# A change to a kernel

A Trainium2 kernel in Tile. Each change is traced through the code before it is run; then its result is given, and at the end why.

## The inputs

From the reference program:

~~~python
D_MODEL = 1024
BATCH = 1
SEQ = 1024
DEPTH = 2
DEC_BATCH = 1
DEC_SEQ = 64
PAST_LEN = 256
CHUNK = 64
N_META = 16
MIX_W = D_MODEL
CONV_W = MIX_W // 4
CONV_K = 3
MLA_HEADS = 8
QK_NOPE = 64
QK_ROPE = 32
V_DIM = 64
MLA_W = MLA_HEADS * V_DIM
Q_LORA = 256
KV_LORA = 128
RWKV_HEAD = 64
RWKV_W = MIX_W - CONV_W - MLA_W
RWKV_HEADS = RWKV_W // RWKV_HEAD
DECAY_LORA = 64
ICLR_LORA = 64
SHIFT_W = 3 * RWKV_W + DECAY_LORA + ICLR_LORA
IN_SPLITS = (CONV_W, CONV_W, CONV_W, CONV_W, Q_LORA, KV_LORA, QK_ROPE, MLA_W, SHIFT_W, RWKV_W)
IN_TOTAL = sum(IN_SPLITS)
IN_OFFSETS = tuple(np.cumsum(IN_SPLITS)[:-1].tolist())
RWKV_OFFSETS = (RWKV_W, 2 * RWKV_W, 3 * RWKV_W, 3 * RWKV_W + DECAY_LORA)
ROPE_BASE = 10000.0
RMS_EPS = 1e-6
GN_EPS = 64e-5
QBLOCK = 128
NEG = -1e30
FAR_CHUNK = 2 ** 30
kernel_name = 'hybrid_conv_mla_rwkv7_stream_step'
~~~

The reference program's inputs, by name, type and shape:

~~~text
x_prompt: float32 [1, 1024, 1024]
x_sample: float32 [1, 64, 1024]
cache_ckv: float32 [2, 1, 256, 128]
cache_krope: float32 [2, 1, 256, 32]
state_conv: float32 [2, 1, 2, 256]
state_shift: float32 [2, 1, 896]
state_wkv: float32 [2, 1, 4, 64, 64]
meta_tokens: float32 [16, 1024]
norm_g: float32 [2, 1024]
w_in: float32 [2, 1024, 3104]
conv_w: float32 [2, 3, 256]
q_norm_g: float32 [2, 256]
w_uq: float32 [2, 256, 768]
kv_norm_g: float32 [2, 128]
w_ukv: float32 [2, 128, 1024]
shift_mu: float32 [2, 896]
decay_w0: float32 [2, 256]
decay_w2: float32 [2, 64, 256]
iclr_a0: float32 [2, 256]
iclr_a2: float32 [2, 64, 256]
key_kk: float32 [2, 256]
key_ka: float32 [2, 256]
bonus_rk: float32 [2, 256]
lnx_w: float32 [2, 256]
lnx_b: float32 [2, 256]
w_out: float32 [2, 1024, 1024]
final_g: float32 [1024]
~~~

## The kernel

This version passes the check below. Parts that the changes do not touch are left out, as marked.

~~~python
from contextlib import ExitStack
import numpy as np
import concourse.bacc as bacc
import concourse.bass as bass
import concourse.tile as tile
from concourse import mybir
from concourse.bass_utils import run_bass_kernel_spmd
F32 = mybir.dt.float32
F32R = mybir.dt.float32r
I32 = mybir.dt.int32
BF16 = mybir.dt.bfloat16
AF = mybir.ActivationFunctionType
ALU = mybir.AluOpType
AX = mybir.AxisListType
DEPTH = 2
D = 1024
KT = 8
SEQ = 1024
NMETA = 16
DEC = 64
PAST = 256
HEADS = 8
NOPE = 64
ROPE = 32
T = DEC + NMETA + SEQ
TP = 1152
PAD0, PAD1 = DEC + NMETA, 128
GN = 384
GROUPS = ((0, 336), (336, 384), (720, 384))
SCALE = (NOPE + ROPE) ** -0.5
RMS_EPS = 1e-6
GN_EPS = 64e-5
BLK = 16
SLOTS = {"x1": (T, 8), "x2": (T, 8), "w": (T, 5), "raw": (1024, 1), "z": (TP, 14), "tp": (TP, 4)}
BANKS = {"sc": 2, "tr": 2, "po": 1, "rw": 2, "rs": 1}
TURNS = ("sc", "tr", "sc", "tr", "po")
NEG = -1e30
PROBS = 8
JOBS = 7
BATCH = 5
LEAN = 0.1
POOL = 100.0
HOLD = 7
HELD = 40
SHARED = (0, 1, 4)
LAST = ((720, 256), (976, 128))
FIRST = 2
ORDER = ("transpose", "outputs", "prepare", "scores")
KR = -1
MIXED = (6, 2, 0, 4, 1, 3, 5)
EARLY = 4
COLUMNS = (*(11 + m for m in MIXED), 18, 19, 0, 1, 2, KR, *range(3, 11), *range(20, 24))
NEVER = 1e9
LEAD = 0.0
NEAR = 0.0
LAZY = -1.3
PACE = 3.4
SIDE = -0.2
CHANGE = 0.2
SOLO = {"sc": ("sc", "rw"), "tr": ("tr",), "fill": ("rs",)}
P_NG, P_QG, P_KVG, P_MU, P_SH, P_A0, P_KK, P_KA, P_RK, P_LW, P_LB, P_CW, P_CS, P_FG, NPAR = (
    0, 8, 10, 11, 18, 25, 27, 29, 31, 33, 35, 37, 43, 47, 55)
C_ID, C_BO, C_TRI, C_TRI0, C_X1, C_X2, C_BLK, NCST = 0, 128, 256, 384, 512, 640, 768, 832
class Engine:
    def __init__(self, meter, name, eng):
        self.meter, self.name, self.eng = meter, name, eng
    def __getattr__(self, op):
        f = getattr(self.eng, op)
        def call(*args, **kw):
            r = f(*args, **kw)
            self.meter.note(self.name, op, args, kw)
            return r
        return call
class Meter:
    def __init__(self, nc):
        self.nc = nc
        self.free = dict.fromkeys(("tensor", "vector", "scalar", "gpsimd", "sync"), 0.0)
        self.seen, self.rings, self.part = {}, {}, (128, 128)
        self.idle = {e: [] for e in self.free}
        for e in self.free:
            setattr(self, e, Engine(self, e, getattr(nc, e)))
    def __getattr__(self, a):
        return getattr(self.nc, a)
    def box(self, x):
        if len(x.ap) < 2 or x.space not in (bass.MemoryType.SB, bass.MemoryType.PSUM):
            return 0, 1, 0, 1
        step = x.ap[0][0] or 1
        f = x.offset % step
        return x.start_partition(), x.start_partition() + x.shape[0], f, f + 1 + sum((n - 1) * d for d, n in x.ap[1:])
    def when(self, x, eng="", write=False):
        a, b, c, d = self.box(x)
        t = 0.0
        for (e, f, g, h), (w, by, r) in self.seen.get(x.name, {}).items():
            if a < f and e < b and c < h and g < d:
                hop = 0.0 if by == eng == "tensor" else 0.25 if eng == "tensor" else 0.07 if by == "tensor" else 0.13
                t = max(t, w + hop, r + hop if write else 0.0)
        return t
    def touch(self, x, eng, t, write):
        m, k = self.seen.setdefault(x.name, {}), self.box(x)
        if write:
            for o in [o for o in m if k[0] <= o[0] and o[1] <= k[1] and k[2] <= o[2] and o[3] <= k[3]]:
                del m[o]
            m[k] = [t, eng, 0.0]
        else:
            e = m.setdefault(k, [0.0, eng, 0.0])
            e[2] = max(e[2], t)
    def note(self, eng, op, args, kw):
        aps = [x for x in args + tuple(kw.values()) if isinstance(x, bass.AP)]
        if not aps:
            return
        outs = [kw["out"] if "out" in kw else args[0]] + ([kw["accum_out"]] if "accum_out" in kw else [])
        ins = [x for x in aps if not any(x is o for o in outs)]
        size = lambda x: int(np.prod(x.shape[1:]))
        n = max(size(x) for x in outs[:1] + ins)
        if eng == "tensor":
            l, r = args[1], args[2]
            p, q = (2, 1) if op == "transpose" else (4, 2) if l.dtype == F32 else (1, 1)
            l, r = (r, l) if op == "transpose" else (l, r)
            cost, late = max(size(r) * p, 2 * size(l) * q) / 2320, 0.0
            if l.dtype == F32 and size(l) <= 64 and op == "matmul":
                cost = 0.02 + size(r) * 2 / 2320
            cost += 0.003
            up = lambda x: 32 if x <= 32 else 64 if x <= 64 else 128
            part = (up(l.shape[0]), up(size(l))) if l.dtype == F32 and op == "matmul" else (128, 128)
            cost += CHANGE if part != self.part else 0.0
            self.part = part
        elif op == "dma_start":
            cost, late = 0.45, 2.0 + size(outs[0]) * outs[0].shape[0] * 4 / 2e5
        else:
            fast = op in ("tensor_copy", "tensor_scalar") and all(x.space == bass.MemoryType.SB for x in aps)
            cost, late = {"vector": 0.1 + n * 0.54e-3 if fast else 0.1 + n * 1.06e-3, "scalar": (0.37 if "accum_out" in kw else 0.18) + n * 0.83e-3,
                          "gpsimd": 0.15 + n * (0.7e-3 if op == "memset" else 2.1e-3 if op == "tensor_tensor" else 3.4e-3)}[eng], 0.0
        t = self.place(eng, max([self.when(x, eng) for x in ins] + [self.when(x, eng, True) for x in outs]), cost)
        for x in ins:
            self.touch(x, eng, t + cost + late, False)
        for x in outs:
            self.touch(x, eng, t + cost + late, True)
    def place(self, eng, t, cost):
        idle = self.idle[eng]
        for i, (a, b) in enumerate(idle):
            s = max(a, t)
            if s + cost <= b:
                idle[i:i + 1] = [x for x in ((a, s), (s + cost, b)) if x[1] - x[0] > 0.05]
                return s
        s = max(t, self.free[eng])
        if s - self.free[eng] > 0.05:
            idle.append((self.free[eng], s))
            del idle[:-40]
        self.free[eng] = s + cost
        return s
    def last(self, name):
        return max((max(w, r) for w, _, r in self.seen.get(name, {}).values()), default=0.0)
    def take(self, tag, tile, bufs):
        ring = self.rings.setdefault(tag, [])
        if len(ring) >= bufs:
            old = min(ring, key=self.last) if tag == "z" else ring[0]
            ring.remove(old)
            self.seen[tile.name] = {(0, 128, 0, 1 << 20): [self.last(old), "", 0.0]}
        ring.append(tile.name)
        return tile
    def room(self, tag, bufs, more=False):
        ring = self.rings.get(tag, [])
        return max(self.last(x) for x in ring[:1 + more]) + 0.25 if len(ring) >= bufs else 0.0
class Net:
    def __init__(self, ctx, tc, nc, I, O, depth):
        self.tc, self.nc, self.I, self.O, self.depth = tc, Meter(nc), I, O, depth
        self.n = 0
        pool = lambda **k: ctx.enter_context(tc.tile_pool(**k))
        self.cp = pool(name="cp", bufs=1)
        self.sp = pool(name="sp", bufs=1)
        self.pp = pool(name="pp", bufs=1, space=bass.MemoryType.PSUM)
    def nm(self, s):
        self.n += 1
        return f"{s}_{self.n}"
    def S(self, tag, s, dt=F32):
        w, bufs = SLOTS[tag]
        return self.nc.take(tag, self.sp.tile([128, w], dt, tag=tag, name=self.nm(s), bufs=bufs), bufs)
    def small(self, s, shape, dt=F32, bufs=1, tag=None):
        return self.nc.take(tag or s, self.sp.tile(shape, dt, tag=tag or s, name=self.nm(s), bufs=bufs), bufs)
    def tmp(self, s, dt=F32):
        return self.nc.take("tmp", self.sp.tile([128, 512], dt, tag="tmp", name=self.nm(s), bufs=4), 4)
    def ps(self, s, tag):
        return self.nc.take(tag, self.pp.tile([128, 512], F32, tag=tag, name=self.nm(s), bufs=BANKS[tag]), BANKS[tag])
    def psp(self, s):
        self.turn = (self.turn + 1) % len(TURNS)
        return self.ps(s, TURNS[self.turn])
    def bank(self, tag):
        if not self.solo:
            return "tr" if tag == "fill" else tag
        x = SOLO.get(tag, (tag,))
        return x[(self.turns.get(tag, -1) + 1) % len(x)]
    def psa(self, s, tag):
        t = self.bank(tag)
        self.turns[tag] = self.turns.get(tag, -1) + 1
        return self.ps(s, t)
    turn, turns, solo, steps, spent = 0, {}, False, 0, 0
    side, inside = [], False
    @property
    def clock(self):
        return self.nc.free["tensor"]
    def due(self, needs):
        t = 0.0
        for x in needs:
            if callable(x):
                t = max(t, 0.0 if x() else NEVER)
            elif isinstance(x, str):
                more, x = x.endswith("+"), x.rstrip("+")
                tag = TURNS[(self.turn + 1) % len(TURNS)] if x == "next" else self.bank(x)
                t = max(t, self.nc.room(tag, BANKS[tag], more))
            else:
                t = max(t, self.nc.when(x, "tensor"))
        return t
    def pump(self):
        if self.inside:
            return
        self.inside, late = True, LAZY if self.steps > self.spent * PACE else SIDE
        while self.side:
            t, q = min(((self.due(q[0]), q) for q in self.side), key=lambda x: x[0])
            if t > self.clock + late:
                break
            self.step(q, self.side)
            self.steps += 1
            late = NEAR
        self.inside = False
        self.solo = not self.side
    def step(self, q, streams):
        try:
            q[0] = next(q[1])
        except StopIteration:
            streams.remove(q)
        return True
# ... lines 232 to 250 left out
    def mm(self, out, lhs, rhs, start, stop, group=True):
        self.nc.tensor.matmul(out, lhs, rhs, start=start, stop=stop, skip_group_check=not group)
        self.pump()
    def tr(self, out, src, ident):
        self.nc.tensor.transpose(out, src, ident)
        self.pump()
    def consts(self):
        nc, I = self.nc, self.I
        self.cst = self.cp.tile([128, NCST], F32, name="cst")
        nc.sync.dma_start(self.cst, I["cst"])
        self.lev = self.cp.tile([128, 2, 64], I32, name="lev")
        nc.sync.dma_start(self.lev, I["lev"])
        self.rot = self.cp.tile([128, T], F32, name="rot")
        nc.sync.dma_start(self.rot, I["rot"])
        self.hide = self.cp.tile([128, 128 + 64 + PAST + PAD0], BF16, name="hide")
        raw = self.S("tp", "hraw")[:, :128 + 64 + PAST + PAD0]
        nc.sync.dma_start(raw, I["hide"])
        nc.gpsimd.tensor_copy(self.hide, raw)
    def c(self, a, n):
        return self.cst[:, a:a + n]
    def params(self, l):
        nc, I = self.nc, self.I
        self.par = self.small("par", [128, NPAR], bufs=2)
        nc.sync.dma_start(self.par, I["par"][l])
        self.na0 = self.small("na0", [128, 2], bufs=2)
        nc.vector.tensor_scalar(self.na0, self.p(P_A0, 2), -1.0, None, op0=ALU.mult)
        self.oka = self.small("oka", [128, 2], bufs=2)
        nc.vector.tensor_scalar(self.oka, self.p(P_KA, 2), -1.0, 1.0, op0=ALU.mult, op1=ALU.add)
    def lora_weights(self, l):
        nc, I = self.nc, self.I
        self.w2 = self.small("w2", [128, 512])
        nc.sync.dma_start(self.w2, I["w2a2"][l])
        self.w0b = self.small("w0b", [128, 256])
        nc.sync.dma_start(self.w0b, I["w0"][l:l + 1, :].to_broadcast([128, 256]))
    def p(self, a, n=1):
        return self.par[:, a:a + n]
    def rsqrt(self, out, ps, scale, eps):
        nc = self.nc
        nc.scalar.activation(out, ps, AF.Ln, scale=scale, bias=eps)
        nc.scalar.activation(out, out, AF.Exp, scale=-0.5)
    def sigmoid(self, out, src, scale=1.0, nbias=None):
        nc = self.nc
        kw = {} if nbias is None else {"bias": nbias}
        nc.scalar.activation(out, src, AF.Exp, scale=-scale, **kw)
        nc.scalar.activation(out, out, AF.Ln, bias=1.0)
        nc.scalar.activation(out, out, AF.Exp, scale=-1.0)
    def halves(self, hi, lo, src):
        nc = self.nc
        nc.scalar.activation(hi, src, AF.Copy)
        nc.vector.tensor_tensor(out=lo, in0=src, in1=hi.bitcast(F32), op=ALU.subtract)
    def rms_inv(self, tiles, width):
        nc = self.nc
        rs = self.S("tp", "rs")
        for a, n in GROUPS:
            ps = self.psp("ssq")
            q = [self.tmp("sq")[:, :n] for _ in tiles]
            for t, x in zip(tiles, q):
                nc.scalar.activation(x, t[:, a:a + n], AF.Square)
            if len(q) > 1:
                nc.vector.tensor_tensor(out=q[0], in0=q[0], in1=q[1], op=ALU.add)
            self.mm(ps[:, :n], self.ones, q[0], start=True, stop=True)
            self.rsqrt(rs[:, a:a + n], ps[:, :n], 1.0 / width, self.eps[:, 0:1])
        return rs
    def sumsq(self, acc, x, k, span):
        nc = self.nc
        a, n = span
        if k == 0:
            nc.scalar.activation(acc[:, a:a + n], x[:, a:a + n], AF.Square)
            return
        t = self.tmp("sqt")
        nc.scalar.activation(t[:, :n], x[:, a:a + n], AF.Square)
        nc.vector.tensor_tensor(out=acc[:, a:a + n], in0=acc[:, a:a + n], in1=t[:, :n], op=ALU.add)
    def inv(self, out, acc, span):
        a, n = span
        ps = self.psp("ssq")
        self.mm(ps[:, :n], self.ones, acc[:, a:a + n], start=True, stop=True)
        self.rsqrt(out[:, a:a + n], ps[:, :n], 1.0 / D, self.eps[:, 0:1])
    def scaled(self, h, x, k, g):
        nc = self.nc
        a, n = GROUPS[g]
        hi, lo = (y[k][:, a:a + n] for y in h)
        nc.scalar.activation(hi, x[:, a:a + n], AF.Copy, scale=self.p(P_NG + k))
        nc.vector.scalar_tensor_tensor(out=lo, in0=x[:, a:a + n], scalar=self.p(P_NG + k), in1=hi.bitcast(F32),
                                       op0=ALU.mult, op1=ALU.subtract)
    def norm(self, out, src, g, b=0, eng=None):
        r = self.rs[:out.shape[0], GROUPS[g][0] + b:GROUPS[g][0] + b + out.shape[1]]
        (eng or self.nc.vector).tensor_tensor(out=out, in0=src, in1=r, op=ALU.mult)
    def columns(self, l):
        nc = self.nc
        raw, split = [], []
        def load(m):
            t = self.S("raw", "wraw")
            if m == KR:
                t = t[:, :KT * 64].rearrange("p (k c) -> p k c", k=KT)
            nc.sync.dma_start(t, self.I["w_kr"][l] if m == KR else self.I["w_in"][l, m])
            raw.append((m, t))
        def halve():
            m, t = raw.pop(0)
            if m == KR:
                w = self.S("w", "wkr", F32R)[:, :KT * 128].rearrange("p (k i c) -> p k i c", k=KT, i=2)
                hi, lo = w[:, :, 0, :], w[:, :, 1, :]
            else:
                w = hi, lo = [self.S("w", x, F32R)[:, :KT * 128] for x in ("whi", "wlo")]
            self.halves(hi, lo, t)
            split.append(w)
# ... lines 356 to 366 left out
    def project(self, w, x, g):
        nc = self.nc
        (wh, wl), (xh, xl) = w, x
        a, n = GROUPS[g]
        ps = self.psp("prj")
        self.spent += 1
        for k in range(KT):
            c = slice(k * 128, (k + 1) * 128)
            self.mm(ps[:, :n], wh[:, c], xh[k][:, a:a + n], start=k == 0, stop=False)
            self.mm(ps[:, :n], wh[:, c], xl[k][:, a:a + n], start=False, stop=False)
            self.mm(ps[:, :n], wl[:, c], xh[k][:, a:a + n], start=False, stop=k == KT - 1)
        return ps
    def silu(self, out, ps, g):
        t = self.tmp("sil")[:, :out.shape[1]]
        self.norm(out, ps, g)
        self.sigmoid(t, out)
        self.nc.gpsimd.tensor_tensor(out=out, in0=out, in1=t, op=ALU.mult)
    def inproj(self, l, h, ms, begin=None, ready=None):
        nc, I, O = self.nc, self.I, self.O
        segs = lambda g: ((0, PAD0, 0), (PAD1, GN, PAD0)) if g == 0 else ((GN * g, GN * g + GN, 0),)
        if begin:
            self.sh = self.small("sh", [128, 7, 2], bufs=1)
        sh = self.sh
        w, xs = {}, {}
        def part(m, g):
            if m not in w:
                w[m], xs[m] = next(self.cols), self.S("tp", "z")
                nc.gpsimd.memset(xs[m][:, PAD0:PAD1], 0.0)
            ps = self.project(w[m], h, g)
            if ready and m == ms[0]:
                ready(g)
            for b, e, s in segs(g):
                self.norm(xs[m][:, b:e], ps[:, s:s + e - b], g, s)
        def shifted(m):
            x, d = xs.pop(m), self.S("tp", "zd")
            nc.vector.tensor_copy(sh[:, m, 0:1], x[:, TP - 1:TP])
            nc.vector.tensor_copy(sh[:, m, 1:2], x[:, DEC - 1:DEC])
            nc.vector.tensor_copy(x[:, PAD1 - 1:PAD1], x[:, PAD0 - 1:PAD0])
            nc.gpsimd.tensor_tensor(out=d[:, 1:TP], in0=x[:, 0:TP - 1], in1=x[:, 1:TP], op=ALU.subtract)
            nc.vector.tensor_tensor(out=d[:, 0:1], in0=self.p(P_SH + m), in1=x[:, 0:1], op=ALU.subtract)
            nc.vector.tensor_scalar(d[:, DEC:DEC + 1], x[:, DEC:DEC + 1], -1.0, None, op0=ALU.mult)
            nc.vector.scalar_tensor_tensor(out=x, in0=d, scalar=self.p(P_MU + m), in1=x, op0=ALU.mult, op1=ALU.add)
            nc.gpsimd.memset(x[:, PAD0:PAD1], 0.0)
            nc.sync.dma_start(self.zd[m], x)
            self.have.add(m)
        first = FIRST if begin else 1
        for q in (ms[:first], *((m,) for m in ms[first:])):
# ... lines 414 to 418 left out
            for m in q:
                shifted(m)
        if len(self.have) == 7:
            nc.sync.dma_start(O["shift"][l], sh)
    def gates(self, l, h, ms):
        nc = self.nc
        for m in ms:
            w = next(self.cols)
            t = self.S("tp", "gate")
            for g, (a, n) in enumerate(GROUPS):
                self.silu(t[:, a:a + n], self.project(w, h, g)[:, :n], g)
                yield
            nc.sync.dma_start(self.gd[m], t[:, :T])
            self.have.add(("gate", m))
    def inproj_rest(self, l, h):
        nc, I, O = self.nc, self.I, self.O
# ... lines 435 to 522 left out
    def key_tiles(self):
        self.kc = self.S("z", "kc", F32R)[:, :4 * PAST].rearrange("p (j i n) -> p j i n", j=2, i=2)
        self.ka = [[self.S("z", "ka", F32R) for _ in range(2)] for _ in range(2)]
    def value_tiles(self):
        vt = [self.S("x1", "v") for _ in range(2)]
        self.nc.gpsimd.memset(vt[1][:, 384:512], 0.0)
        self.v = [vt[b < 4][:, 128 * (b % 4 if b < 4 else b - 4):128 * (b % 4 if b < 4 else b - 4) + 128] for b in range(12)]
        self.vs = lambda b, m: vt[b < 4][:, 128 * (b if b < 4 else b - 4):128 * ((b if b < 4 else b - 4) + m)]
    def attn_shared(self, g):
        nc = self.nc
        for i in range(2):
            for j in range(2):
                if g is None:
                    d, x = self.kc[:, j, i, :], self.krs[0][i]
                else:
                    a, n = GROUPS[g]
                    d, x = self.ka[j][i][:, a:a + n], self.krs[1][i][:, a:a + n]
                nc.scalar.activation(d[64:96], x, AF.Copy)
                nc.vector.tensor_copy(d[96:128], x)
    def attn_load(self, l, pr):
        nc, I = self.nc, self.I
        u = self.small("u", [128, 512], tag=("tri", "lora")[pr % 2])
        w = {"cc": u[:, 0:256], "uk": u[:, 256:384], "uv": u[:, 384:512]}
        nc.sync.dma_start(w["uk"], I["w_uk"][l, :, 128 * pr:128 * (pr + 1)])
        nc.sync.dma_start(w["cc"], I["ckvc"][l])
        nc.sync.dma_start(w["uv"], I["w_uv"][l, :, 128 * pr:128 * (pr + 1)])
        return w
    def attn_load_uq(self, l, pr):
        raw, t = self.S("raw", "uq")[:, 0:512], self.S("w", "uq", F32R)
        self.nc.sync.dma_start(raw, self.I["w_uq"][l, pr])
        self.halves(t[:, 0:512], t[:, 512:1024], raw)
        return t[:, 0:512], t[:, 512:1024]
    def attn_keys(self, w, g):
        a, n = (0, PAST) if g is None else GROUPS[g]
        ps = self.psa("upk", "sc")
        self.mm(ps[:, :n], w["uk"], w["cc"] if g is None else self.ckv[:, a:a + n], start=True, stop=True)
        for j in range(2):
            hi, lo = ((self.kc[0:64, j, i, :] if g is None else self.ka[j][i][0:64, a:a + n]) for i in range(2))
            self.halves(hi, lo, ps[64 * j:64 * j + 64, :n])
    def attn_values(self, w, b, m):
        cc, ckv = w["cc"], self.ckv
        src = [cc[:, 0:128], cc[:, 128:256], ckv[:, 0:PAD0], ckv[:, DEC:PAD0]]
        src += [ckv[:, PAD0 + 128 * j:PAD0 + 128 * (j + 1)] for j in range(8)]
        ps = self.psa("val", "sc")
        n = src[b].shape[1]
        for i in range(m):
            self.mm(ps[:n, 128 * i:128 * (i + 1)], src[b + i], w["uv"], start=True, stop=True)
        self.evict(self.vs(b, m)[:n], ps[:n, :128 * m])
    def evict(self, out, ps):
        nc = self.nc
        if nc.free["scalar"] < nc.free["vector"] + LEAN:
            nc.scalar.activation(out, ps, AF.Copy)
        else:
            nc.vector.tensor_copy(out, ps)
    def cq_tiles(self):
        self.cqs = [self.S("x1", "cqhi", F32R) for _ in range(2)], [self.S("z", "cqlo", F32R) for _ in range(2)]
    def cq_halves(self, g):
        a, n = GROUPS[g]
        for k in range(2):
            self.halves(*(x[k][:, a:a + n] for x in self.cqs), self.cq[k][:, a:a + n])
    def queries(self, w, q0, n):
        nc, (wh, wl), (ch, cl) = self.nc, w["uq"], self.cqs
        if n > 256:
            hi, lo = (self.S("w", "qa", F32R)[:, :2 * n].rearrange("p (j n) -> p j n", j=2) for _ in range(2))
            v = [self.psa("upq", "sc")[:, :n].unsqueeze(1) for _ in range(2)]
        else:
            hi, lo = self.S("w", "qa", F32R)[:, :1024].rearrange("p (i j n) -> i p j n", i=2, j=2)
            ps = self.psa("upq", "sc").rearrange("p (j n) -> p j n", j=2)
            v = [ps[:, j:j + 1] for j in range(2)]
        for j in range(2):
            for k in range(2):
                c, t = slice(128 * (2 * k + j), 128 * (2 * k + j + 1)), slice(q0, q0 + n)
                for i, (a, b) in enumerate(((wh, ch), (wh, cl), (wl, ch))):
                    self.mm(v[j][:, 0, :], a[:, c], b[k][:, t], start=k == i == 0, stop=k == 1 and i == 2)
        for d, h, x in [(ps, hi, lo)] if n <= 256 else [(v[j], hi[:, j:j + 1], lo[:, j:j + 1]) for j in range(2)]:
            j = d.shape[1]
            t = self.tmp("qt")[:, :j * n].rearrange("p (j n) -> p j n", j=j)
            nc.vector.tensor_tensor(out=t, in0=d, in1=self.rot[:, q0:q0 + n].unsqueeze(1).to_broadcast([128, j, n]), op=ALU.mult)
            nc.scalar.activation(h, t, AF.Copy)
            nc.gpsimd.tensor_tensor(out=x, in0=t, in1=h.bitcast(F32), op=ALU.subtract)
        return hi, lo
    def score(self, ps, q, k, start, stop):
        for i, (a, b) in enumerate(((q[0], k[0]), (q[0], k[1]), (q[1], k[0]))):
            self.mm(ps, a, b, start=start and i == 0, stop=stop and i == 2)
    def attention(self, l):
        nc = self.nc
        span = lambda u: (0, PAD0) if u < 0 else (PAD0 + 256 * u, 256)
        units = [(pr, u) for pr in range(4) for u in range(-1, 4)]
        steps = [(pr, u, j) for pr, u in units for j in range(2)]
        at = {x: n for n, x in enumerate(steps)}
        qa, keyed, valued, pt, turned, gates = {}, set(), set(), {}, [], {}
        count = {"scored": 0, "begun": 0, "p": 0, "out": 0, "jobs": 0}
        reached = lambda what, x: (lambda: count[what] >= x)
        def prepare():
            yield (lambda: self.prepped,)
            self.key_tiles()
            w = self.attn_load(l, 0)
            for pr in range(4):
                def query(u):
                    if pr == 0:
                        if u < 3:
                            self.cq_halves(u)
                    yield *w["uq"], *(x[1][:, span(u)[0]:sum(span(u))] for x in self.cqs), "sc"
                    if u:
                        qa[pr, u] = self.queries(w, *span(u))
                    else:
                        q = self.queries(w, 0, 336)
                        qa[pr, -1], qa[pr, 0] = ([x[:, :, b:e] for x in q] for b, e in ((0, PAD0), (PAD0, 336)))
                for g in (None, 0, 1, 2):
                    if pr == 0:
                        self.attn_shared(g)
                    yield reached("scored", at[pr, -1, 0]), w["uk"], w["cc"], "sc"
                    self.attn_keys(w, g)
                    keyed.add((pr, g))
                    if pr and g is None:
                        yield from query(0)
                if pr == 0:
                    yield (lambda: self.projected,)
                    w["uq"] = self.attn_load_uq(l, 0)
                    self.cq_tiles()
                    yield from query(0)
                    self.value_tiles()
                for x in ((0, 2), (2, 1), (3, 1), (4, 4), (8, 4)):
                    yield reached("out", 5 * pr), w["uv"], "sc"
                    self.attn_values(w, *x)
                    valued.add((pr, x[0]))
                self.valued = pr == 3
                for u in (1, 2, 3):
                    yield (reached("begun", at[pr, u - 1, 0]),)
                    yield from query(u)
                    self.halved = self.halved or u == 2
                self.queried = pr == 3
                if pr < 3:
                    yield (reached("begun", at[pr, 3, 0]),)
                    w = self.attn_load(l, pr + 1)
                    w["uq"] = self.attn_load_uq(l, pr + 1)
        def scores():
            for pr, u, j in steps:
                blocks = range(1 if u < 0 else 2)
                yield (lambda: (pr, u) in qa and (pr, max(0, min(2, u))) in keyed and count["p"] + len(blocks) <= PROBS,)
                ka = self.ka[j]
                count["begun"] += 1
                count["p"] += len(blocks)
                st = self.small("st", [128, 16], bufs=4)
                out = []
                for i in blocks:
                    m = PAD0 if u < 0 else 128
                    n = PAST + PAD0 if u < 0 else NMETA + 128 * (2 * u + i + 1)
                    if n > 1024:
                        cuts = [0, NMETA, NMETA + 512, n]
                    else:
                        npc = -(-n // 512)
                        cuts = [n * c // npc for c in range(npc + 1)]
                    npc = len(cuts) - 1
                    q = [x[:, j, 128 * i:128 * i + m] for x in qa[pr, u]]
                    nm, sm, den, mi = (st[:m, a:b] for a, b in ((6 * i, 6 * i + npc), (6 * i + 3, 6 * i + 6), (12 + i, 13 + i), (14 + i, 15 + i)))
                    pcs = []
                    for c, (b, e) in enumerate(zip(cuts, cuts[1:])):
                        tag = "sc" if e - b > NMETA else "tr"
                        if u < 0:
                            yield *q, self.kc[:, j], ka[0][:, 0:PAD0], ka[1][:, 0:PAD0], tag
                        else:
                            yield *q, ka[0][:, DEC + b:DEC + e], ka[1][:, DEC + b:DEC + e], tag
                        ps = self.psa("sc", tag)
                        if u < 0:
                            self.mm(ps[:m, :n], self.hide[:, :m], self.hide[:, 192:192 + n], start=True, stop=False)
                            self.score(ps[:m, 0:PAST], q, [self.kc[:, j, x, :] for x in range(2)], False, False)
                            self.score(ps[:m, PAST:n], q, [x[:, 0:PAD0] for x in ka], False, True)
                        else:
                            last = c == npc - 1
                            self.score(ps[:, :e - b], q, [x[:, DEC + b:DEC + e] for x in ka], True, not last)
                            if last:
                                self.mm(ps[:, e - b - 64:e - b], self.hide[:, 0:128], self.hide[:, 128:192], start=False, stop=True)
                        nc.vector.tensor_reduce(out=nm[:, c:c + 1], in_=ps[:m, :e - b], op=ALU.max, axis=AX.X, negate=True)
                        pcs.append((b, e, ps))
                    if npc == 1:
                        mi, sm = nm, den
                    else:
                        nc.vector.tensor_reduce(out=mi, in_=nm, op=ALU.min, axis=AX.X)
                    p = self.S("x2", "p")[:m]
                    for c, (b, e, ps) in enumerate(pcs):
                        nc.scalar.activation(p[:, b:e], ps[:m, :e - b], AF.Exp, bias=mi, accum_out=sm[:, c:c + 1])
                    if npc > 1:
                        nc.vector.tensor_reduce(out=den, in_=sm[:, :npc], op=ALU.add, axis=AX.X)
                    nc.vector.reciprocal(den, den)
                    if nc.free["gpsimd"] + 1.2e-3 * n + POOL < nc.free["vector"]:
                        nc.gpsimd.tensor_tensor(out=p[:, :n], in0=p[:, :n], in1=den.to_broadcast([m, n]), op=ALU.mult)
                    else:
                        nc.vector.tensor_scalar(p[:, :n], p[:, :n], den, None, op0=ALU.mult)
                    out.append(p[:, :n])
                pt[pr, u, j] = out
                count["scored"] += 1
                self.scored = count["scored"]
        def jobs(u):
            if u < 0:
                n = PAD0
                return [[(0, 128, 0, n, 0, True, False), (1, 128, 2 * n, n, 0, False, False)], [(2, n, 0, n, 0, False, True)]]
            x = [[(3, 128, 0, 256, 0, True, False)]]
            x += [[(4 + k, 128, 0, 256, 0, False, False)] for k in range(2 * u + 1)]
            return x + [[(4 + 2 * u + 1, 128, 0, 128, 128, False, True)]]
        def transpose():
            for pr, u in units:
                yield (reached("scored", at[pr, u, 1] + 1),)
                ps2 = [pt[pr, u, j] for j in range(2)]
                q0, n = span(u)
                gates[pr, u] = self.small("gt", [128, 256], bufs=2)
                nc.sync.dma_start(gates[pr, u][:, :n], self.gd[2 + pr, :, q0:q0 + n])
                for js in jobs(u):
                    key = lambda b: (0, 128, PAST)[b] if u < 0 else 0 if b == 3 else NMETA + 128 * (b - 4)
                    yield lambda: len(turned) - count["jobs"] < JOBS, *ps2[0], *ps2[1], "tr"
                    ps = self.psa("tr", "tr")
                    for b, k, c, m, o, _, _ in js:
                        for j, p in enumerate(ps2):
                            for i, x in enumerate(p):
                                if o <= 128 * i:
                                    w, d = x.shape[0], c + j * m + 128 * i - o
                                    self.tr(ps[:k, d:d + w], x[:, key(b):key(b) + k], self.c(C_ID, w)[:w])
                    k, e = js[0][1], max(x[2] + 2 * x[3] for x in js)
                    t = self.small("pt", [128, 512], bufs=JOBS)[:k, :e]
                    self.evict(t, ps[:k, :e])
                    turned.append(t)
                count["p"] -= len(ps2[0]) + len(ps2[1])
        def outputs():
            for pr, u in units:
                todo, po, seen = jobs(u), None, set()
                while todo:
                    size = -(-len(todo) // -(-len(todo) // BATCH))
                    batch, todo = todo[:size], todo[size:]
                    blocks = [b for js in batch for b, *_ in js]
                    yield (lambda: len(turned) >= count["jobs"] + size and all((pr, 4 * (b // 4) if b > 3 else 0 if b < 2 else b) in valued for b in blocks),)
                    ts = turned[count["jobs"]:count["jobs"] + size]
                    yield *ts, *(self.v[b][:k] for js in batch for b, k, *_ in js), *(() if po else ("po",))
                    po = po or self.ps("po", "po")
                    xs = [(t, *x) for t, js in zip(ts, batch) for x in js][::-1]
                    for i, (t, b, k, c, m, o, _, _) in enumerate(xs):
                        for j in range(2):
                            r = slice(64 * j, 64 * j + 64)
                            self.mm(po[r, o:o + m], self.v[b][:k, r], t[:, c + j * m:c + (j + 1) * m], start=j not in seen,
                                    stop=not todo and i == len(xs) - 1, group=False)
                            seen.add(j)
                    count["jobs"] += size
                q0, n = span(u)
                yo = self.small("yo", [128, 256], bufs=2)
                nc.vector.tensor_tensor(out=yo[:, :n], in0=po[:, :n], in1=gates[pr, u][:, :n], op=ALU.mult)
                nc.sync.dma_start(self.yd[4 + pr, :, q0:q0 + n], yo[:, :n])
                count["out"] += 1
        return [locals()[x]() for x in ORDER]
    def rwkv(self, l):
        parts = [(g, hp) for hp in range(2) for g in range(3)]
        made, begun, done = {}, set(), {}
        def prep():
            for i, p in enumerate(parts):
                if i:
                    yield (lambda: i - 1 in begun,)
                yield (lambda: {6, p[1], 2 + p[1], 4 + p[1]} <= self.have,)
                yield from self.rwkv_prep(l, i, *p)
                made[i] = self.made
            self.prepped = True
        def scan():
            for i, p in enumerate(parts):
                yield (lambda: i in made,)
                begun.add(i)
                yield from self.rwkv_scan(l, i, *p, *made[i])
                done[i] = self.scanned
        def finish():
            for i, p in enumerate(parts):
                yield (lambda: i in done and ("gate", p[1]) in self.have,)
                yield from self.rwkv_finish(l, *p, *done[i])
        return [finish(), scan(), prep()]
    def state_tile(self):
        self.turns_of_state += 1
        return self.states[self.turns_of_state % len(self.states)]
    def rwkv_tag(self, i):
        return "z"
    def rwkv_prep(self, l, i, g, hp):
        nc, I, O = self.nc, self.I, self.O
        tag = self.rwkv_tag(i)
        S = lambda s: self.S(tag, s)
        gc = slice(GN * g, GN * (g + 1))
        room = self.small("lora", [128, 512])
        lora = room[:, :GN]
        nc.sync.dma_start(lora, self.zd[6, :, gc])
        wl = lora[0:64]
        self.sigmoid(wl, wl, 2.0)
        nc.vector.tensor_scalar(wl, wl, 2.0, -1.0, op0=ALU.mult, op1=ALU.add)
        wr = S("wr")
        r, k, v = (wr[:, GN * x:GN * (x + 1)] for x in range(3))
        for x, m in ((k, 2), (r, 0), (v, 4)):
            nc.sync.dma_start(x, self.zd[m + hp, :, gc])
        yield lora, k, "rw"
        rp = lambda s: self.ps(s, "rw")
        hc = slice(128 * hp, 128 * hp + 128)
        wa, wq = S("wa"), S("wq")
        third = lambda w, x: w[:, GN * x:GN * (x + 1)]
        e1, e2, a = (third(wa, x) for x in range(3))
        kk, rn, bb = (third(wq, x) for x in range(3))
        ch = lambda x: x.rearrange("p (c t) -> p c t", t=64)
        pair = lambda x: x.rearrange("p (t c n) -> p t c n", c=2, n=64)
        cs = lambda t, c: slice(128 * t + 64 * c, 128 * t + 64 * c + 64)
        cr = lambda c: slice(64 * c, 64 * c + 64)
        def turned(src, ts=range(3)):
            ps = rp("tm")
            for x, t in enumerate(ts):
                self.tr(ps[:, 128 * x:128 * (x + 1)], src(t), self.c(C_ID, 128))
            return ps[:, :GN].rearrange("p (t f) -> p t f", f=128)
        ps = rp("ldp")
        for t in range(3):
            self.mm(ps[:, 128 * t:128 * (t + 1)], lora[:, 128 * t:128 * (t + 1)], self.w2[:, hc],
                    start=True, stop=True)
        nc.vector.tensor_tensor(out=bb.rearrange("p (t f) -> p t f", f=128),
                                in0=ps[:, :GN].rearrange("p (t f) -> p t f", f=128),
                                in1=self.w0b[:, hc].unsqueeze(1).to_broadcast([128, 3, 128]), op=ALU.add)
        self.sigmoid(bb, bb)
        ps = rp("icl")
        self.mm(ps[:, :GN], self.w2[:, 256 + 128 * hp:384 + 128 * hp], lora, start=True, stop=True)
        nc.scalar.activation(kk, k, AF.Square, scale=self.p(P_KK + hp))
        self.sigmoid(a, ps[:, :GN], nbias=self.na0[:, hp:hp + 1])
        yield kk, "rw"
        ps = rp("kkn")
        self.mm(ps[:, :GN], self.c(C_BO, 128), kk, start=True, stop=True)
        nc.vector.tensor_scalar(rn, ps[:, :GN], 1e-24, None, op0=ALU.max)
        nc.scalar.activation(rn, rn, AF.Ln)
        nc.scalar.activation(rn, rn, AF.Exp, scale=-0.5)
        nc.vector.scalar_tensor_tensor(out=kk, in0=k, scalar=self.p(P_KK + hp), in1=rn, op0=ALU.mult, op1=ALU.mult)
        yield bb, "rw"
        ps = rp("cum")
        for t in range(3):
            tri = self.c(C_TRI0 if g == 0 and t == 0 else C_TRI, 128)
            self.mm(ps[:, 128 * t:128 * (t + 1)], bb[:, 128 * t:128 * (t + 1)], tri, start=True, stop=True)
        nc.scalar.activation(e1, ps[:, :GN], AF.Exp)
        nc.scalar.activation(e2, ps[:, :GN], AF.Exp, scale=-1.0)
        dc = self.small("dc", [128, 6], bufs=2)
        nc.gpsimd.tensor_copy(dc, ch(e1)[:, :, 63])
        wb, wt, wx = S("wb"), S("wt"), S("wx")
        ar = wb.rearrange("p (t s n) -> p t s n", t=3, n=64)
        kb, at = wt[:, 0:768], third(wt, 2).rearrange("p (t f) -> p t f", t=3)
        kb6 = kb.rearrange("p (c f) -> p c f", f=128)
        ks = wx[:, 0:768].rearrange("p (t s n) -> p t s n", t=3, n=64)
        kt, bk = ks[:, :, 0:4:3, :], ks[:, :, 1:3, :]
        yield a, kk, e2
        nc.vector.tensor_tensor(out=rn, in0=kk, in1=a, op=ALU.mult)
        nc.vector.tensor_tensor(out=bk, in0=pair(rn), in1=pair(e2), op=ALU.mult)
        for c in range(2):
            nc.vector.scalar_tensor_tensor(out=ar[:, :, 1 - c, 1:64], in0=pair(kk)[:, :, c, 1:64], scalar=-1.0, in1=pair(e1)[:, :, c, 0:63],
                                           op0=ALU.mult, op1=ALU.mult)
            nc.vector.tensor_scalar(ar[:, :, 1 - c, 0:1], pair(kk)[:, :, c, 0:1], -1.0, None, op0=ALU.mult)
        nc.vector.tensor_tensor(out=ar[:, :, 2:6:3, :], in0=pair(r), in1=pair(e1), op=ALU.mult)
        nc.vector.tensor_scalar(a, a, self.p(P_KA + hp), self.oka[:, hp:hp + 1], op0=ALU.mult, op1=ALU.add)
        nc.vector.tensor_tensor(out=k, in0=k, in1=a, op=ALU.mult)
        nc.vector.tensor_tensor(out=kt, in0=pair(k), in1=pair(e2), op=ALU.mult)
        nc.vector.scalar_tensor_tensor(out=r, in0=r, scalar=self.p(P_RK + hp), in1=k, op0=ALU.mult, op1=ALU.mult)
        yield bk, ar, "rw+"
        wi = wa
        v4 = lambda x, n: x.rearrange("p (j t n) -> p j t n", j=2, n=n)
        X1, X2 = v4(wq[:, 0:768], 128), v4(wx[:, 0:768], 128)
        AV = v4(wq[:, 768:1152], 64)
        A, Tm, Pm = (v4(third(wi, i), 64) for i in range(3))
        quad = [(t, c) for t in range(3) for c in range(2)]
        msk = lambda x, n: self.c(x, n).unsqueeze(1).to_broadcast([128, 3, n])
        arc = lambda t, c, j: ar[cr(j), t, 0:6:5, :] if c else ar[cr(j), t, 1:3, :]
        def chunks(X, lhs, m, swap):
            pj = [rp("x0"), rp("x1")]
            for t, c in quad:
                x = 1 - c if swap else c
                for j in range(2):
                    self.mm(pj[j][cr(x), 128 * t:128 * (t + 1)].rearrange("p (i n) -> p i n", i=2), lhs[cr(j), t, c, :],
                            arc(t, c, j), start=True, stop=True)
            def masked(j):
                p3 = pj[j][:, :GN].rearrange("p (t n) -> p t n", t=3)
                nc.vector.tensor_tensor(out=X[:, j], in0=p3, in1=msk(m, 128), op=ALU.mult)
                if X is X1:
                    nc.scalar.activation(A[:, j], p3[:, :, 0:64], AF.Copy)
            return masked
        self.bursts += 1
        masked = chunks(X1, bk, C_X1, True)
        for j in range(2):
            masked(j)
        dg = self.small("dg", [128, 6, BLK])
        nc.vector.tensor_reduce(out=dg, in_=wq[:, 0:768].rearrange("p (t n) -> p t n", n=128)[:, :, 0:64].rearrange("p t (b k) -> p t k b", k=BLK),
                                op=ALU.add, axis=AX.X)
        scr = nc.dram_tensor(f"tri{l}_{g}_{hp}", (3, 6, 8, BLK, BLK), F32).ap()
        nc.sync.dma_start(scr[0].rearrange("t b r k -> (b r) t k"), dg)
        tri = self.small("tri", [128, 512])[:48].rearrange("p (i r k) -> p i r k", i=2, k=BLK)
        nc.sync.dma_start(tri[:, 0], scr[0].rearrange("t b r k -> (t b) r k"))
        yield kt, "rw"
        for ts in ((0, 1, 2), (3, 4, 5)):
            o = turned(lambda t: wx[:, 128 * t:128 * (t + 1)], ts)
            self.evict(kb[:, 128 * ts[0]:128 * ts[0] + GN].rearrange("p (t f) -> p t f", f=128), o)
        yield r, "rw"
        ps = rp("bon")
        self.mm(ps[:, :GN], self.c(C_BO, 128), r, start=True, stop=True)
        nc.vector.tensor_tensor(out=third(wx, 2), in0=ps[:, :GN], in1=v, op=ALU.mult)
        yield v, "rw"
        uv = wr[:, 0:768]
        uv6 = uv.rearrange("p (c f) -> p c f", f=128)
        o = turned(lambda t: v[:, 128 * t:128 * (t + 1)])
        self.evict(uv.rearrange("p (t c f) -> p t c f", t=3, c=2), o.unsqueeze(2).to_broadcast([128, 3, 2, 128]))
        yield ar, "rw"
        nc.scalar.activation(at, turned(lambda t: wb[:, GN * t:GN * t + 128]), AF.Copy)
        up, tm = tri[:, 0], tri[:, 1]
        flat, room = tri.rearrange("p i r k -> p (i r k)"), room[:48]
        nc.gpsimd.memset(flat[:, 0:BLK * BLK:BLK + 1], 1.0)
        h = BLK // 2
        two = flat[:, 0:2 * (h * BLK + h)].rearrange("p (b x) -> p b x", b=2)[:, :, 0:h * BLK].rearrange("p b (r k) -> p b r k", k=BLK)[:, :, :, 0:h]
        for n in range(1, h - 1):
            o = [48, 2, n, h - 1 - n]
            part = room[:, 0:2 * n * (h - 1 - n)].rearrange("p (b r k) -> p b r k", b=2, r=n)
            nc.vector.tensor_tensor(out=part, in0=two[:, :, :n, n:n + 1].to_broadcast(o), in1=two[:, :, n:n + 1, n + 1:].to_broadcast(o), op=ALU.mult)
            nc.vector.tensor_tensor(out=two[:, :, :n, n + 1:], in0=two[:, :, :n, n + 1:], in1=part, op=ALU.add)
# ... lines 932 to 937 left out
        nc.vector.tensor_copy(tm, up.rearrange("p r k -> p k r"))
        nc.sync.dma_start(scr[1:3].rearrange("x t b r k -> (t b) x r k"), tri)
        dq, dt = dg, self.small("dt", [128, 6, BLK])
        wide = lambda x: x.unsqueeze(2).to_broadcast([128, 6, 4, BLK])
        blk = self.c(C_BLK, 64).rearrange("p (b k) -> p b k", k=BLK).unsqueeze(1).to_broadcast([128, 6, 4, BLK])
        Q = wq[:, 0:768].rearrange("p (t n) -> p t n", n=128)[:, :, 0:64]
# ... lines 944 to 949 left out
        def prod(lhs, rhs, ps, cc=slice(0, 64)):
            o = ps[:, :GN].rearrange("p (t n) -> p t n", n=64)
            for t in range(6):
                for c in range(2):
                    self.mm(o[cr(c), t, cc], lhs[cr(c), t, :], rhs[cr(c), t, cc], start=True, stop=True)
            return o
        def block(dst, r, cc, o):
            rows = lambda c: slice(64 * c + r.start, 64 * c + r.stop)
            nc.scalar.activation(dst[rows(0), :, cc], o[rows(0), :, cc], AF.Copy)
            nc.vector.tensor_copy(dst[rows(1), :, cc], o[rows(1), :, cc])
# ... lines 960 to 1004 left out
    def rwkv_scan(self, l, i, g, hp, dc, wb, kb, uv, wq, wx):
        nc, I, O = self.nc, self.I, self.O
# ... lines 1007 to 1014 left out
        for t, c in quad:
# ... lines 1016 to 1026 left out
            else:
                yield s, "rs"
                sd = self.small("sd", [128, 128])
                nc.scalar.activation(sd, s, AF.Copy, scale=dc[:, ci:ci + 1])
                ps = rp("xp")
# ... lines 1032 to 1062 left out
    def rwkv_finish(self, l, g, hp, ps, wq, wx):
        nc, bon = self.nc, wx[:, 2 * GN:3 * GN]
        y, sq, fm = wq[:, 0:GN], wq[:, GN:2 * GN], wq[:, 2 * GN:3 * GN]
        gs = self.small("gs", [128, 2, 6], bufs=2)
        v6 = lambda x: x.rearrange("p (c n) -> p c n", n=64)
        b6 = lambda i: gs[:, i, :].unsqueeze(2).to_broadcast([128, 6, 64])
# ... lines 1069 to 1092 left out
    def mix(self, main, side, streams, fill):
        self.solo = self.prepped = self.projected = self.valued = self.queried = self.halved = False
        self.scored = self.steps = self.spent = self.bursts = 0
        streams = [[(), q] for q in streams]
        early = streams[ORDER.index("prepare")]
        self.side = [[(), q] for q in side] + [early]
        for _ in main:
            pass
        self.projected, self.spent = True, NEVER
        self.side.remove(early)
        self.race(streams, fill)
        assert not self.side
    def half_weight(self, l, m, i):
        raw, t = self.S("raw", "wraw")[:, 0:512], self.S("w", "wo", F32R)
        hi, lo = t[:, 0:512], t[:, 512:1024]
        self.nc.sync.dma_start(raw, self.I["w_out"][l, m, :, 512 * i:512 * (i + 1)])
        self.halves(hi, lo, raw)
        return hi, lo
    def outproj_first(self, l, xres):
# ... lines 1112 to 1123 left out
        def load(m):
            if m:
                ws[m] = self.half_weight(l, m, 0)
            self.xn.append(self.S("z", "xn"))
            nc.sync.dma_start(self.xn[m][:, :T], xres[m])
        slot = lambda m: m < 4 or m < 6 and self.halved or m == 6 and self.valued or self.queried
        for m in range(KT):
            if m == len(self.xn):
                yield (lambda: slot(m),)
                load(m)
# ... lines 1134 to 1147 left out
    def outproj(self, l, h):
# ... lines 1149 to 1173 left out
        for ms in ((0, 1, 2), (3,), (4,), (5, 6, 7)):
            for m in ms:
                ws[m] = self.half_weight(l, m, 1)
            for g in range(3):
                for m in ms:
                    for a, n in LAST if g == 2 and m == 7 and not h else (GROUPS[g],):
                        part(m, g, a, n)
                        if len(todo) > len(done):
                            done.append(todo[-1])
                            self.inv(acc, acc, done[-1])
# ... lines 1184 to 1190 left out
    def output(self, x, acc, a, n):
        nc, per = self.nc, min(4, T // n)
        r = acc[:, a:a + n]
        for b in range(0, KT, per):
            ks = range(b, min(b + per, KT))
            out = self.S(("x1", "x2")[b // per % 2], "out")[:, :len(ks) * n].rearrange("p (k n) -> p k n", n=n)
            for k in ks:
                c, o = x[k][:, a:a + n], out[:, k - b, :]
                if k in SHARED:
                    nc.gpsimd.tensor_tensor(out=o, in0=c, in1=r, op=ALU.mult)
                else:
                    nc.vector.scalar_tensor_tensor(out=o, in0=c, scalar=self.p(P_FG + k), in1=r, op0=ALU.mult, op1=ALU.mult)
            nc.sync.dma_start(self.O["y"][b:b + len(ks), :, a:a + n].rearrange("k p n -> p k n"), out)
    def run(self):
        nc, I, O, tc = self.nc, self.I, self.O, self.tc
# ... lines 1206 to 1208 left out
        self.ones = self.cp.tile([128, 128], F32, name="ones")
        nc.vector.memset(self.ones, 1.0)
        self.eps = self.cp.tile([128, 2], F32, name="eps")
        nc.vector.memset(self.eps[:, 0:1], RMS_EPS)
        nc.vector.memset(self.eps[:, 1:2], GN_EPS)
        def load(g):
            a, n = GROUPS[g]
            for k in range(KT):
                nc.sync.dma_start(x[k][:, a:a + n], I["x"][k, :, a:a + n])
# ... lines 1218 to 1224 left out
        self.states, self.turns_of_state = [self.cp.tile([128, 128], F32, name=f"state{i}") for i in range(4)], 0
# ... lines 1226 to 1231 left out
        for l in range(self.depth):
            self.yd = nc.dram_tensor(f"yd{l}", (KT, 128, T), F32).ap()
            self.gd = nc.dram_tensor(f"gd{l}", (6, 128, T), F32).ap()
            self.zd = nc.dram_tensor(f"zd{l}", (7, 128, TP), F32).ap()
            self.rs = self.S("w", "rs")
            def begin(g):
                if l == 0:
                    for k in range(KT):
                        self.scaled(h, x[k], k, g)
                    for k in range(KT):
                        self.sumsq(acc, x[k], k, GROUPS[g])
# ... lines 1243 to 1251 left out
            if not last:
                self.cols = self.columns(l + 1)
                next(self.cols)
                xres = nc.dram_tensor(f"xd{l}", (KT, 128, T), F32).ap()
                for k in range(KT):
                    nc.sync.dma_start(xres[k], x[k][:, :T])
def build(tc, nc, I, O, depth=DEPTH):
    with ExitStack() as ctx:
        Net(ctx, tc, nc, I, O, depth).run()
def constants():
# ... lines 1262 to 1280 left out
    same = (i[:, None] // 64) == (i[None, :] // 64)
    cst[:, C_BO:C_BO + 128] = same
    tri = np.where(same & (i[:, None] <= i[None, :]), -np.exp(-0.5), 0.0)
    cst[:, C_TRI:C_TRI + 128] = tri
    cst[:, C_TRI0:C_TRI0 + 128] = np.where(i[:, None] < PAD0, tri, 0.0)
    n = np.arange(64)
    up, upi = f[:, None] < n[None, :], f[:, None] <= n[None, :]
# ... lines 1288 to 1298 left out
def pack(a):
    g = {k: np.asarray(v) for k, v in a.items()}
    L = DEPTH
    x = np.concatenate([g["x_sample"][0], g["meta_tokens"], g["x_prompt"][0]], 0)
    cw, ql, kvl, rw = 256, 256, 128, 256
# ... lines 1304 to 1309 left out
    def tiles(w, starts, n=128):
        k = w.shape[1] // 128
        w = w.reshape(L, k, 128, w.shape[2])
        out = [w[:, :, :, s:s + n].transpose(0, 2, 1, 3).reshape(L, 128, k * n) for s in starts]
        return np.ascontiguousarray(np.stack(out, 1))
# ... lines 1315 to 1343 left out
OUTS = {"y": (KT, 128, T), "ckv": (DEPTH, 128, T), "kr": (DEPTH, ROPE, T), "conv": (DEPTH, 2, 2, 128, 2),
        "shift": (DEPTH, 128, 7, 2), "wkv": (DEPTH, 2, 2, 128, 64)}
def unpack(r):
    cc = np.ascontiguousarray
    y = r["y"].reshape(D, T).T
    ckv, kr = (r[n].transpose(0, 2, 1)[:, None] for n in ("ckv", "kr"))
    conv = r["conv"].transpose(0, 2, 4, 1, 3).reshape(DEPTH, 2, 2, 256)
    shift = r["shift"].transpose(0, 3, 2, 1).reshape(DEPTH, 2, 896)
    wkv = r["wkv"].reshape(DEPTH, 2, 4, 64, 64).transpose(0, 1, 2, 4, 3)
    return tuple(cc(o) for o in (
        y[PAD0:][None], y[:DEC][None],
        ckv[:, :, DEC:], kr[:, :, DEC:], conv[:, 1][:, None], shift[:, 0][:, None], wkv[:, 0][:, None],
        ckv[:, :, :DEC], kr[:, :, :DEC], conv[:, 0][:, None], shift[:, 1][:, None], wkv[:, 1][:, None]))
def kernel(**inputs):
    arrays = pack(inputs)
    nc = bacc.Bacc("TRN2", target_bir_lowering=False, num_devices=1, dynamic_dma_scratch_size=1024)
    I = {k: nc.dram_tensor(k, v.shape, mybir.dt.from_np(v.dtype), kind="ExternalInput").ap() for k, v in arrays.items()}
    O = {k: nc.dram_tensor("o_" + k, s, F32, kind="ExternalOutput").ap() for k, s in OUTS.items()}
    with tile.TileContext(nc) as tc:
        build(tc, nc, I, O)
    r = run_bass_kernel_spmd(nc, [arrays], core_ids=[0])
    return unpack({k: np.asarray(r.results[0]["o_" + k]) for k in OUTS})
~~~

## The check

Each version is built for the chip and then run in the instruction-level simulator with its race detector on. The run must end, and the outputs must be finite and agree with the reference within bounds. A version can fail by a data race, a semaphore race, a deadlock, NaN or inf, wrong values, a read of memory that it has not written, or a refusal by the build. The simulator fills memory that was never written with NaN and refuses most reads of bytes that still belong to an earlier tile. Tile gives a tile its slot at its first write; tiles of one tag take their slots in the order in which the code first writes them, while other ready work may be reordered; a deadlock over slots is found when the kernel is built. The race detector takes semaphore waits and drains, with what follows from them, as order. Queue order serves between TensorE's matmuls and transposes, except in the row-tile case below; on another engine it does not order a compute instruction's write after an earlier compute instruction's read, whatever the distance. It also counts as data races, when nothing orders them, two engines on one PSUM bank and 32-partition quadrant, reads included; two matmuls from different row tiles of one tiling mode into one bank and quadrant; and two Pool instructions in which different Q7 cores both read or both write the same 16 partitions, the cores being counted from each operand's start partition. A wait on an engine's compute instruction covers its earlier compute instructions. Most reads of SBUF or PSUM bytes last written under another tensor's name are refused, padding included.

## Change 1, to the kernel above

~~~diff
--- before.py
+++ after.py
@@ -36,8 +36,9 @@
 TURNS = ("sc", "tr", "sc", "tr", "po")
 NEG = -1e30
 PROBS = 8
-JOBS = 7
-BATCH = 5
+JOBS = 9
+BATCH = 9
+RING = ("pt",) * 7 + ("tri", "lora")
 LEAN = 0.1
 POOL = 100.0
 HOLD = 7
@@ -738,7 +739,8 @@
                                     w, d = x.shape[0], c + j * m + 128 * i - o
                                     self.tr(ps[:k, d:d + w], x[:, key(b):key(b) + k], self.c(C_ID, w)[:w])
                     k, e = js[0][1], max(x[2] + 2 * x[3] for x in js)
-                    t = self.small("pt", [128, 512], bufs=JOBS)[:k, :e]
+                    tag = RING[len(turned) % JOBS]
+                    t = self.small(tag, [128, 512], bufs=RING.count(tag))[:k, :e]
                     self.evict(t, ps[:k, :e])
                     turned.append(t)
                 count["p"] -= len(ps2[0]) + len(ps2[1])
~~~

### Trace

1. Hunks in order.
 - Constants: `JOBS` 7 to 9, `BATCH` 5 to 9, new `RING` of seven "pt" entries, then "tri", "lora".
 - `transpose`: tile number `len(turned)` takes tag `RING[n % 9]`, shape [128, 512], with 7 bufs for "pt" and 1 each for "tri" and "lora". `JOBS` also gates `len(turned) - count["jobs"] < JOBS`.

2. Shapes and space. "tri" and "lora" tiles are already [128, 512] F32 with one buffer in `rwkv_prep` and `attn_load`. The "pt" ring stays at 7, so there is no SBUF growth. `RING.count(tag)` gives 7, 1, 1, matching the other declarations.

3. Numbering. `jobs(u)` gives 2, 3, 5, 7, 9 tiles for u = -1..3, 26 per head pair. Pair 0: u=-1 holds 0-1, u=0 2-4, u=1 5-9, u=2 10-16, u=3 17-25. "tri" gets 7, 16, 25, 34, 43, ...; "lora" gets 8, 17, 26, 35, 44, ...

4. Does `BATCH = 9` starve the trace? For u=3 `size` is 9, so `outputs` needs 9 turned tiles beyond `count["jobs"]`. The gate lets the ninth in when the difference is 8. Tiles 17-25 can all be traced with jobs = 17, so the generators proceed. Tile 26 must wait for the (0,3) batch.

5. Who else holds "tri" and "lora" then? `attn_load` takes `("tri", "lora")[pr % 2]`: pair 0 tri, 1 lora, 2 tri, 3 lora. Pair 0's weights are last read by `attn_values` (8,4), traced before `query(1)`; tile 7 belongs to u=1, whose scores need `qa[0, 1]`. The old tri contents are finished in trace order. Tile 8 on lora follows the RWKV preparation, closed by `self.prepped` on the printed lines.

6. Pair 1's weights. `yield (reached("begun", at[pr, 3, 0]),)` is begun >= 8, so they load into lora once step (0,2,1) has begun. Tile 17 needs `reached("scored", 10)`, two score steps later. `race` is left out, but the load is due at 0 well before that, so the expected lora order is tile 8, w(1), tile 17.

7. What releases w(1)? Its readers are `attn_keys` for pair 1 and all five `attn_values` of pair 1. The latter yield `reached("out", 5 * pr)`, out >= 5, so they are traced only after the output of (0,3), which reads tile 17. Thus tile 17's first write waits on matmuls that come after its own consumer in the code. In the code's order this is a circle.

8. Can reordering open it? The value matmuls read w["uv"] and `ckv` and write PSUM; they do not read tile 17. Their evictions write `self.v`, allocated once in `value_tiles`, and must follow the (0,3) matmuls that read old v. Those read blocks 3 to 11 in reverse, block 3 with tile 17 last, so group (3,1) cannot be evicted before tile 17 is consumed. The other groups are free of tile 17 if ranges are told apart.

9. PSUM for the last three. `psa("val", "sc")` alternates "sc" and "rw", two banks each. Three consecutive groups go X, Y, X and fit. With a score, key or query piece traced between them, the turns may become X, Y, X, Y, X; the third value group then needs an X bank besides the one that (3,1) holds, and if that one is blocked as well, the cycle closes. `race` decides that interleaving, unseen. If each of v's two tiles is ordered as a whole, (0,2), (2,1) and (3,1) all wait for the matmul that reads tile 17, and with the turns X, Y, X, Y, X group (8,4) needs a third X bank, so it closes too.

10. Correction to step 7: the cycle is not closed by the trace alone; it needs step 9 or a scheduler that does not advance so much later work past tile 17.

11. Repetitions. Pair 2's weights take tri before tile 43, first of (1,3); pair 3's take lora before tile 71 in (2,3). Each waits likewise on values traced after out >= 10 and 15. Two layers give six occasions for the bank pattern to go wrong.

12. Data. If every slot is granted, tile names carry the dependencies: evictions write `[:k, :e]`, and output slices lie within. Ranges are as before, and the test `j not in seen` for group starts is unchanged. No race or stale read follows.

13. Weighing: the riskiest access is tile 17's write to lora while w(1) still awaits readers held behind tile 17's output. Only reordering of the value matmuls into spare banks saves it, and that must succeed six times. A slot deadlock at build is the likelier forecast, with a pass the remaining possibility.

Verdict before the run: it deadlocks (chance of passing: 30 in 100).

### Result

The version deadlocked.

~~~text
DeadlockException: Deadlock detected!
Tile gt_755_5604 (needed by I-5605, InstDMACopy from kernel.py::71) is waiting for a slot of tag 'gt' of pool 'sp' (bufs=2); all of that tag's slots are held by gt_684_5289, gt_717_5427.
Tile lora_714_5420 (needed by I-5421, InstActivation from kernel.py::71) is waiting for a slot of tag 'lora' of pool 'sp' (bufs=1); all of that tag's slots are held by u_699_5353.
Tile tr_747_5557 (needed by I-5558, InstMatmult from kernel.py::71) is waiting for a slot of tag 'tr' of pool 'pp' (bufs=2); all of that tag's slots are held by tr_713_5415, tr_745_5550.
Tile xn_1245_7896 (needed by I-7897, InstDMACopy from kernel.py::71) is waiting for a slot of tag 'z' of pool 'sp' (bufs=14); all of that tag's slots are held by ckv_194_1518, cqlo_600_4921, cqlo_601_4922, ka_574_4738, ka_575_4739, ka_576_4740, ka_577_4741, kc_573_4737, xn_1073_7074, xn_1181_7577, xn_786_5737, xn_789_5744, xn_882_6181, xn_955_6529.
Tile pt_746_5555 (needed by I-5556, InstActivation from kernel.py::71) is waiting for a slot of tag 'pt' of pool 'sp' (bufs=7); all of that tag's slots are held by pt_695_5343, pt_697_5350, pt_727_5477, pt_733_5504, pt_735_5511, pt_742_5541, pt_744_5548.
Tile upk_773_5673 (needed by I-5674, InstMatmult from kernel.py::71) is waiting for a slot of tag 'rw' of pool 'pp' (bufs=2); all of that tag's slots are held by sc_753_5590, upk_763_5636.
Tile sc_784_5721 (needed by I-5722, InstMatmult from kernel.py::71) is waiting for a slot of tag 'sc' of pool 'pp' (bufs=2); all of that tag's slots are held by sc_750_5567, sc_774_5679.
Tile wraw_880_6176 (needed by I-6178, InstDMACopy from kernel.py::71) is waiting for a slot of tag 'raw' of pool 'sp' (bufs=1); all of that tag's slots are held by uq_864_6095.
If the tiles on a line above must be live at the same time, raise bufs= for their tag or give some of them another tag.
  line 1364, in kernel: with tile.TileContext(nc) as tc:
~~~

## Trying a fix

The first lines to read say that `lora_714` waits for the single "lora" slot, held by `u_699`, the weights of pair 1. `begun` reaches `at[0, 3, 0]`, 8, when step (0,2,1) begins, so those weights can load before ring tile 8 is traced; the names suggest tile 8, ahead of the order in step 6. Their value readers yield `reached("out", 5)`, and their evictions overwrite values that pair 0's outputs read, outputs that need `lora_714`. The `RING` entries "tri" and "lora" set this off; pair 2 meets it on "tri". The other waits follow behind. A repair has to keep every pair's weights outside the ring. "w2" has the same shape and one buffer, and its printed readers end before `self.prepped`; no SBUF is added and nine tiles stay available.

~~~diff
--- before.py
+++ after.py
@@ -543,5 +543,5 @@
     def attn_load(self, l, pr):
         nc, I = self.nc, self.I
-        u = self.small("u", [128, 512], tag=("tri", "lora")[pr % 2])
+        u = self.small("u", [128, 512], tag="w2")
         w = {"cc": u[:, 0:256], "uk": u[:, 256:384], "uv": u[:, 384:512]}
         nc.sync.dma_start(w["uk"], I["w_uk"][l, :, 128 * pr:128 * (pr + 1)])
~~~

Each pair's values are traced before the next pair's weights load, so one "w2" slot suffices. Ring tile n now waits only for tile n - 9, whose outputs the `JOBS` gate has already traced, or for another tile of its tag that frees a slot sooner. The slot circle is gone and the space total is unchanged. The risk is a left-out call of `lora_weights` for the next layer before attention ends, or another bank pattern exposed by batches of nine; both seem less likely than a pass. Chance of passing: 82 in 100.

The patched version passed the check.

The pass bears out "w2" as a place for the weights and leaves the nine-tile ring in place; it was not run on a chip. The patch cures the fault. "Ring tile n now waits only for tile n - 9" is too wide: tiles 7 and 8 first wait for RWKV tiles. "A repair has to keep every pair's weights outside the ring" is too strict: it is enough that no reader of the weights depends on the output of a ring tile that waits for their slot. The alternation of two weight slots is given up. The left-out `lora_weights` call, open in the forecast, did no harm here.

## Why change 1 failed

The deciding rule is Tile's: tiles of one tag take their slots in the order in which the code first writes them. On a tag with one slot, as "lora" and "tri" are here, a holder traced earlier must therefore be read out before the ring tile behind it can be written. Before the change every turned tile lay on "pt", and "tri" and "lora" served the weights during attention, so no turned tile waited for a slot that weights held.

On a chip. The build stops while the instructions are being ordered, so no program exists and nothing reaches a chip.

The trace in hindsight. Step 7 decided it: the slot's weights are read to the end after outputs that need the waiting tile. The mechanism is right, but the tile and order are wrong.

Step 6, "the expected lora order is tile 8, w(1), tile 17", is false: w(1) is traced ahead of tile 8. With `PROBS = 8`, units (0,1) and (0,2) use 4 + 4, so `begun` can reach 8 first.

Step 13, "the riskiest access is tile 17's write to lora", is false: tile 8's write is the one stuck.

Step 9 leaned on the unseen `race`; the message shows "sc" and "rw" both full, held by score and key tiles with no value tile among them, so not in the pattern it described. `upk_773`, a key tile whose matmul reads the same weights, is itself waiting for an "rw" bank, so even a reader traced before the values could not be moved ahead. Step 11's later occasions were never reached in the failing version, and the patched version removes them. The counts in step 3 hold: 2, 3, 5, 7, 9, total 26.

To carry over. When tiles of a ring are moved onto a tag that other tiles also use, list every first write of that tag in trace order, letting each stream run ahead as far as its gates (here `PROBS`) allow. Then check that no holder's reader depends, through data or through slots, on the tile waiting for its slot or on that tile's consumer. A reader traced after that consumer is the warning sign; it is harmless only if it can be scheduled ahead or another tile of the tag frees a slot sooner.
